# A change to a kernel

A Trainium2 kernel in raw Bass. Each change is traced through the code before it is run; then its result is given, and at the end why.

## The inputs

From the reference program:

~~~python
D_MODEL = 2048
BATCH = 1
SEQ = 256
DEPTH = 1
BRANCH_W = D_MODEL // 2
N_BRANCHES = 3
CONV_A_WIDTH = 31
ATT_PATTERNS = ((128, 1), (512, 4), (2048, 16))
ATT_GROUPS = len(ATT_PATTERNS)
ATT_HEADS = 8
ATT_HEAD_DIM = BRANCH_W // ATT_HEADS
ATT_W = ATT_GROUPS * ATT_HEADS * ATT_HEAD_DIM
ATT_BLOCK = 128
CONV_C_WIDTH = 3
OFF_Q = 2 * BRANCH_W
OFF_K = OFF_Q + ATT_W
OFF_V = OFF_K + ATT_W
OFF_C = OFF_V + ATT_W
OFF_G = OFF_C + 3 * BRANCH_W
N_IN = OFF_G + N_BRANCHES * D_MODEL
MOE_EXPERTS = 64
MOE_TOPK = 8
MOE_GROUPS = 8
MOE_TOPK_GROUPS = 4
MOE_FFN = D_MODEL // 8
MOE_SHARED_FFN = MOE_FFN
MOE_ROUTED_SCALE = 2.5
MOE_BLOCK = 128
LN_EPS = 1e-5
NEG_INF = -1e30
kernel_name = "hybrid_gated_conformer_dilated_shortconv_moe"
_drawn_inputs = setup_inputs
def setup_inputs(seed: int = 0) -> dict:
    key = jax.random.key(seed)
    ks = jax.random.split(key, 21)
    L, D, F = DEPTH, D_MODEL, MOE_FFN
    beta = (8.0 * DEPTH) ** -0.25
    def nrm(k, shape, scale):
        return jax.random.normal(k, shape, jnp.float32) * scale
    return {
        "x": nrm(ks[0], (BATCH, SEQ, D), 1.0),
        "w_in": nrm(ks[1], (L, D, N_IN), D ** -0.5),
        "conv_a_w": nrm(ks[2], (L, CONV_A_WIDTH, BRANCH_W), CONV_A_WIDTH ** -0.5),
        "conv_a_b": nrm(ks[3], (L, BRANCH_W), 0.01),
        "ln_a_g": 1.0 + nrm(ks[4], (L, BRANCH_W), 0.01),
        "ln_a_b": nrm(ks[5], (L, BRANCH_W), 0.01),
        "conv_c_w": nrm(ks[6], (L, CONV_C_WIDTH, BRANCH_W), CONV_C_WIDTH ** -0.5),
        "w_branch": nrm(ks[7], (L, N_BRANCHES, BRANCH_W, D), BRANCH_W ** -0.5),
        "w_out": nrm(ks[8], (L, D, D), D ** -0.5 * beta),
        "ln1_g": 1.0 + nrm(ks[9], (L, D), 0.01),
        "ln1_b": nrm(ks[10], (L, D), 0.01),
        "router_w": nrm(ks[11], (L, D, MOE_EXPERTS), D ** -0.5),
        "router_bias": nrm(ks[12], (L, MOE_EXPERTS), 0.01),
        "w_gate": nrm(ks[13], (L, MOE_EXPERTS, D, F), D ** -0.5),
        "w_up": nrm(ks[14], (L, MOE_EXPERTS, D, F), D ** -0.5),
        "w_down": nrm(ks[15], (L, MOE_EXPERTS, F, D), F ** -0.5 * beta),
        "ws_gate": nrm(ks[16], (L, D, MOE_SHARED_FFN), D ** -0.5),
        "ws_up": nrm(ks[17], (L, D, MOE_SHARED_FFN), D ** -0.5),
        "ws_down": nrm(ks[18], (L, MOE_SHARED_FFN, D), MOE_SHARED_FFN ** -0.5 * beta),
        "ln2_g": 1.0 + nrm(ks[19], (L, D), 0.01),
        "ln2_b": nrm(ks[20], (L, D), 0.01),
    }
def setup_inputs(seed=0):
    import zlib
    import numpy as np
    out = dict(_drawn_inputs(seed))
    spreads = {}
    factors = {'conv_a_b': 3.419, 'ln_a_g': 4.488, 'ln_a_b': 10.77, 'ln2_g': 33.893, 'ln2_b': 33.377}
    for name, (base, spread) in spreads.items():
        noise = np.random.default_rng([zlib.crc32(name.encode()), seed]).standard_normal(out[name].shape)
        drawn = base * np.exp(spread * noise) if base else spread * noise
        out[name] = __import__('jax').numpy.asarray(drawn.astype(out[name].dtype))
    for name, factor in factors.items():
        out[name] = (out[name] * factor).astype(out[name].dtype)
    return out
~~~

## The kernel

This version passes the check below. Parts that the changes do not touch are left out, as marked.

~~~python
from contextlib import ExitStack
import concourse.bass as bass
from concourse import mybir
P = 128
F32 = mybir.dt.float32
F32R = mybir.dt.float32r
I32 = mybir.dt.int32
U32 = mybir.dt.uint32
ACT = mybir.ActivationFunctionType
ALU = mybir.AluOpType
AX_X = mybir.AxisListType.X
KB = 1024
N_GROUPS_ATT = 3
# ... lines 14 to 25 left out
RING = 6
# ... lines 27 to 29 left out
        self.ring = j % 4
        self.bank = j % 2
        self.half = j % 2
        self.raw = (j // 2) % 2
        self.raw_count = base // 4 + (length // 4) * i + j // 4 + 1
        self.bank_count = base // 2 + (length // 2) * i + j // 2
        self.first = isinstance(i, int) and base + length * i + j < 4
        self.first_bank = isinstance(i, int) and base + length * i + j < 2
def build(nc, x, w_in, conv_a_w, conv_a_b, ln_a_g, ln_a_b, conv_c_w, w_branch, w_out, ln1_g, ln1_b,
          router_w, router_bias, w_gate, w_up, w_down, ws_gate, ws_up, ws_down, ln2_g, ln2_b, out):
    DEPTH, D, N_IN = w_in.shape
    assert DEPTH == 1
    TOK = x.shape[1]
    TT = TOK // P
    KT = D // P
    C = conv_a_w.shape[2]
    CT = C // P
    TAPS_A = conv_a_w.shape[1]
    TAPS_C = conv_c_w.shape[1]
    HEADS = CT
# ... lines 50 to 57 left out
    ALPHA = float((2.0 * DEPTH) ** 0.25)
# ... lines 59 to 61 left out
    MAX_JOBS = TOK * TOPK // SLOTS
    N_PAR = TAPS_A + 3 + TAPS_C
    HALF = HEADS // 2
    assert TT == 2 and KT == 16 and CT == 8 and FT == 2
    ctx = ExitStack()
    with ctx:
        base0 = -(-nc.sbuf_base // 32) * 32
        def at(name, shape, dt, kb):
            return nc.alloc_sbuf_tensor_at(name, shape, dt, offset=base0 + int(kb * KB))
        def sem(name):
            return ctx.enter_context(nc.semaphore(name))
        raw = [at(f"raw{r}", [P, 4096], F32, 16 * r) for r in range(2)]
        w_hi = at("w_hi", [P, 4, 2048], F32R, 32)
# ... lines 75 to 80 stand in the diff
        dist_mod = at("dist_mod", [P, 2, 2 * P], I32, 149)
        q_k = at("q_k", [P, 2 * N_GROUPS_ATT, HALF, TOK], F32, 128)
        q_t, k_t = q_k[:, 0:N_GROUPS_ATT, :, :], q_k[:, N_GROUPS_ATT:, :, :]
        v_rows = at("v_rows", [P, N_GROUPS_ATT, HALF, TT, P], F32, 152)
# ... lines 85 to 90 stand in the diff
        att_p = [at(f"att_p{r}", [P, N_GROUPS_ATT * 2 * P], F32, 180 + 3 * r) for r in range(2)]
        a_pad = at("a_pad", [P, CT, TAPS_A - 1 + TOK], F32, 188)
        c_pad = at("c_pad", [P, CT, TAPS_C - 1 + TOK], F32, 188)
        gated = [at(f"gated{r}", [P, 2, TOK], F32, 188 + 2 * r) for r in range(2)]
        p_t = [at("p_t0", [P, N_GROUPS_ATT, P], F32, 203), at("p_t1", [P, 2 * N_GROUPS_ATT, P], F32, 197)]
        mask = at("mask", [P, N_GROUPS_ATT, 2, P], F32, 200)
        a_sig = [at(f"a_sig{r}", [P, TOK], F32, 203 + r) for r in range(2)]
        a_sq = at("a_sq", [P, CT, TOK], F32, 197)
        gates = at("gates", [P, CT, TOK], F32, 197)
        par = at("par", [P, CT, N_PAR], F32, 205)
# ... lines 101 to 115 left out
        merged_hi = at("merged_hi", [P, KT, TOK], F32R, 96)
        merged_lo = at("merged_lo", [P, KT, TOK], F32R, 112)
# ... lines 118 to 120 left out
        ring = [at(f"ring{r}", [P, 2, 2048], F32, 16 * r) for r in range(RING)]
# ... lines 122 to 164 left out
        before = at("before", [P, P], F32, 205.75)
        ps_proj = [nc.alloc_psum_tensor(f"ps_proj{r}", [P, 512], F32) for r in range(2)]
        ps_s = [nc.alloc_psum_tensor(f"ps_s{r}", [P, 1024], F32) for r in range(2)]
        ps_t = nc.alloc_psum_tensor("ps_t", [P, 1024], F32)
        turn_ring = [ps_s[0][:, 0:512], ps_s[0][:, 512:1024]]
        x_ring = turn_ring + [ps_t[:, 0:512], ps_t[:, 512:1024]]
        turned_p = [ps_s[0][:, 512:1024], ps_t[:, 0:768]]
        attended = [ps_t[:, 768:768 + P], ps_t[:, 768 + P:768 + 2 * P]]
        y_bank = [ps_s[c // 2][:, c % 2 * 512:(c % 2 + 1) * 512] for c in range(4)]
        y_half = [ps_s[0], ps_s[1]]
        swing = [ps_t[:, 0:512], ps_t[:, 512:1024]]
        shared_bank = [ps_proj[0][:, :], ps_proj[1][:, :], swing[0], swing[1]]
# ... lines 177 to 188 left out
        sh_up_v = ws_up.rearrange("e (p t) f -> e p (t f)", p=P)
        sh_down_v = ws_down.rearrange("e (t p) c -> e p t c", p=P)
        s_x = [sem(f"s_x{tt}") for tt in range(TT)]
        s_par, s_const, s_residue, s_turned, s_xhi, s_xlo = map(sem, (
            "s_par", "s_const", "s_residue", "s_turned", "s_xhi", "s_xlo"))
        s_raw = [sem(f"s_raw{r}") for r in range(2)]
        s_hi, s_lo, s_mm = map(sem, ("s_hi", "s_lo", "s_mm"))
        s_ev = [sem(f"s_ev{r}") for r in range(2)]
        s_scored, s_masked, s_exp, s_norm, s_pturn, s_pt, s_av, s_att = map(sem, (
# ... lines 198 to 203 stand in the diff
            "s_xr", "s_lnp", "s_var", "s_std", "s_scaled"))
        s_hturn, s_tokact, s_tokdve, s_hhi, s_hlo, s_rw, s_logit, s_score, s_chosen, s_count, s_counted, s_tab, s_bias = map(
            sem, ("s_hturn", "s_tokact", "s_tokdve", "s_hhi", "s_hlo", "s_rw", "s_logit", "s_score", "s_chosen", "s_count",
                  "s_counted", "s_tab", "s_bias"))
        s_tokturn, s_shgu, s_shsig, s_shhid, s_shturn, s_shht, s_shd, s_shacc = map(sem, (
            "s_tokturn", "s_shgu", "s_shsig", "s_shhid", "s_shturn", "s_shht", "s_shd", "s_shacc"))
        s_w = [sem(f"s_w{r}") for r in range(RING)]
        s_jobw = [sem(f"s_jobw{r}") for r in range(RING)]
        s_unit, s_select, s_gathered, s_xt, s_wmm, s_slotw, s_gu, s_sig, s_hidden, s_hturned, s_ht = map(sem, (
            "s_unit", "s_select", "s_gathered", "s_xt", "s_wmm", "s_slotw", "s_gu", "s_sig", "s_hidden", "s_hturned", "s_ht"))
        s_spread, s_spreadt, s_down, s_yhi, s_ylo, s_comb, s_acc = map(sem, (
            "s_spread", "s_spreadt", "s_down", "s_yhi", "s_ylo", "s_comb", "s_acc"))
        s_ln2p, s_done, s_turned_par, s_par_t, s_jobs, s_jobsel = map(sem, (
            "s_ln2p", "s_done", "s_turned_par", "s_par_t", "s_jobs", "s_jobsel"))
        s_stats, s_centered = map(sem, ("s_stats", "s_centered"))
        s_out = [sem(f"s_out{tt}") for tt in range(TT)]
        s_shifted = [sem(f"s_shifted{tt}") for tt in range(TT)]
        s_pool, s_dve = map(sem, ("s_pool", "s_dve"))
        def seg(name, n, length, base):
            return {"name": name, "n": n, "len": length, "base": base, "unroll": name in ("aval", "cc")}
        segs, units = [], 0
        for name, n, length in (("qk0", 6, 4), ("v0", 3, 4), ("aval", CT // 4, 4), ("agate", CT // 4, 4),
                                ("qk1", 6, 4), ("v1", 3, 4), ("cc", CT // 4, 4), ("ch", CT // 4, 4),
                                ("cb", CT // 4, 4), ("gb", 6, 12), ("out", KT // 4, 4)):
# ... lines 228 to 231 left out
        def chunk(name, i, c):
            if name in ("qk0", "v0", "qk1", "v1"):
                first = {"qk": 0, "v0": 6, "v1": 6}[name if name in ("v0", "v1") else "qk"]
                col = OFF_Q + first * C + i * C + int(name[-1]) * (C // 2) + c * 256
            elif name == "aval":
                col = i * 512 + c * 256
            elif name == "agate":
                col = C + i * 512 + c * 256
            elif name in ("cb", "cc", "ch"):
                col = OFF_C + ("cb", "cc", "ch").index(name) * C + i * 512 + c * 256
            elif name == "gb" and c < 4:
                col = OFF_G + i * (D // 2) + c * 256
            elif name == "gb":
                return w_branch_v[:, bass.ds((i // 2) * CT, CT), bass.ds((i % 2) * (D // 2) + (c - 4) * 512, 512)]
            else:
                return w_out_v[:, :, bass.ds(i * 512 + c * 256, 256)]
            return w_in_v[:, :, bass.ds(col, 256)]
        def wide(name, j):
            return name == "gb" and j >= 8
        def raw_half(u, w):
            if w:
                return raw[u.raw][:, :].rearrange("p (t c) -> p t c", t=CT)[:, :, u.half * 256:u.half * 256 + 256]
            return raw[u.raw][:, :].rearrange("p (t c) -> p t c", t=KT)[:, :, u.half * P:u.half * P + P]
        def tiles(ring, u, w):
            return ring[:, u.ring, :].rearrange("p (t c) -> p t c", t=CT if w else KT)
        def by_pair(name):
# ... lines 258 to 265 stand in the diff
                def body(i, s=s, prev=prev):
                    for j in range(s["len"]):
                        u = Unit(s["base"], s["len"], i, j)
                        per_unit(s["name"], i, j, u)
                        if j >= 3:
                            evacuate(s["name"], i, j - 3, Unit(s["base"], s["len"], i, j - 3))
                        elif not (isinstance(i, int) and i == 0):
                            jj = s["len"] + j - 3
                            evacuate(s["name"], i - 1, jj, Unit(s["base"], s["len"], i - 1, jj))
                        elif prev is not None:
# ... lines 276 to 305 left out
        def evacuated(eng, name):
            for r in range(2):
                eng.wait_ge(s_ev[r], at_seg[name]["base"] // 2)
# ... lines 309 to 326 left out
        def _(sp):
            for tt in range(TT):
                sp.dma_start(x_rows[:, tt, :], x2[tt * P:(tt + 1) * P, :]).then_inc(s_x[tt], 16)
            for s in segs:
                def body(i, s=s):
                    for c in range(s["len"] // 2):
# ... lines 333 to 335 left out
                        if s["name"] == "gb" and c >= 4:
                            dst = raw[u.raw][:, :].rearrange("p (t c) -> p t c", t=CT)
                        else:
                            dst = raw[u.raw][:, :].rearrange("p (t c) -> p t c", t=KT)
                        sp.dma_start(dst, chunk(s["name"], i, c)).then_inc(s_raw[u.raw], 16)
# ... lines 341 to 347 left out
            sp.wait_ge(s_mm, units)
            sp.dma_start(ring[2][:, :, :], sh_down_v[0]).then_inc(s_w[2], 16)
# ... lines 350 to 375 left out
            for half in range(2):
                cols = slice(half * (D // 2), (half + 1) * (D // 2))
                sp.wait_ge(s_out[1], half + 1)
                sp.dma_start(out2[P:2 * P, cols], acc[:, 1, cols]).then_inc(s_done, 16)
            sp.wait_ge(s_done, 16 * 3)
        @block.gpsimd
        def _(pool):
            pool.memset(ident[:, :], 0.0).then_inc(s_pool, 1)
            pool.memset(ones[:, :], 1.0).then_inc(s_const, 1)
            pool.wait_ge(s_pool, pool_done(1))
            pool.affine_select(out=ident[:, :], in_=ident[:, :], compare_op=ALU.not_equal, fill=1.0, base=0,
                               pattern=[[-1, P]], channel_multiplier=1).then_inc(s_const, 1)
            pool.iota(dist[:, :], pattern=[[-1, 2 * P]], base=P, channel_multiplier=1).then_inc(s_const, 1)
            pool.memset(a_pad[:, :, 0:TAPS_A - 1], 0.0).then_inc(s_const, 1)
# ... lines 390 to 396 left out
            pool.affine_select(out=m, in_=m, compare_op=ALU.is_ge, fill=MASKED, base=0,
                               pattern=[[1, 2 * P]], channel_multiplier=-1).then_inc(s_const, 1)
            for j in range(CT):
                pool.wait_ge(s_asig, j + 1)
                row = a_pad[:, j, TAPS_A - 1:]
                pool.tensor_tensor(row, row, a_sig[j % 2][:, :], ALU.mult).then_inc(s_glu, 1)
            pool.wait_ge(s_conv, CT * TAPS_A)
            pool.memset(c_pad[:, :, 0:TAPS_C - 1], 0.0).then_inc(s_const, 1)
            pool.wait_ge(s_att, 4 * HALF)
            pool.memset(merged[:, :, :], 0.0).then_inc(s_pool, 1)
            pool.wait_ge(s_pool, pool_done(1))
            def add_branch(i, k):
                w = 4 * i + k
                pool.wait_ge(s_gated, w + 1)
                if not (isinstance(w, int) and w == 0):
                    pool.wait_ge(s_added, w)
                m = merged[:, bass.ds((i % 2) * CT + 2 * k, 2), :]
                pool.tensor_tensor(m, m, gated[k % 2][:, :, :], ALU.add).then_inc(s_added, 1)
# ... lines 415 to 419 left out
            pool.wait_ge(s_mm, BASE_OUT)
# ... lines 421 to 436 left out
            pool.tensor_tensor(acc[:, 0, :], acc[:, 0, :], ln2_gt[:, :], ALU.mult).then_inc(s_centered, 1)
            pool.wait_ge(s_centered, 2)
            pool.tensor_tensor(acc[:, 0, :], acc[:, 0, :], ln2_bt[:, :], ALU.add).then_inc(s_out[0], 1)
        @block.scalar
        def _(act):
            row = 0
            for v, k in ((conv_a_w[0], TAPS_A), (conv_a_b, 1), (ln_a_g, 1), (ln_a_b, 1), (conv_c_w[0], TAPS_C)):
                act.dma_start(par_rows[row:row + k, :], v).then_inc(s_par, 16)
                row += k
            for n in range(8):
                act.wait_ge(s_turned, n + 1)
                tt, t = n // 4, n % 4 * 4
                nc.scalar.activation(x_hi[:, t:t + 4, tt * P:(tt + 1) * P],
                                     x_ring[n % 4].rearrange("p (t c) -> p t c", t=4), ACT.Copy).then_inc(s_xhi, 1)
            def split(name, i, j, u):
                if u.half == 0:
                    act.wait_ge(s_raw[u.raw], 16 * u.raw_count)
                if not u.first:
                    act.wait_ge(s_mm, u.n - 3)
# ... lines 456 to 498 stand in the diff
                    w = N_GROUPS_ATT * P * (r + 1)
                    act.wait_ge(s_masked, n + 1)
                    nc.scalar.activation(att_p[r][:, 0:w], att_p[r][:, 0:w], ACT.Exp, bias=neg_max[r],
                                         accum_out=row_sum[r]).then_inc(s_exp, 1)
            def take_probs(half, head):
                for r in range(2):
                    n = 2 * (HALF * half + head) + r
                    act.wait_ge(s_pturn, n + 1)
                    if HALF * half + head:
                        act.wait_ge(s_av, HALF * half + head)
                    nc.scalar.activation(p_t[r][:, :, :],
                                         turned_p[r][:, 0:3 * (r + 1) * P].rearrange("p (a b) -> p a b", b=P),
                                         ACT.Copy).then_inc(s_pt, 1)
            def take_values(half, head):
                act.wait_ge(s_av, HALF * half + head + 1)
                for r in range(2):
                    nc.scalar.activation(branch[:, 1, HALF * half + head, r * P:(r + 1) * P], attended[r],
                                         ACT.Copy).then_inc(s_att, 1)
            def attend(half, w):
                if 7 <= w < 7 + HALF:
                    take_values(half, w - 7)
                if 6 <= w < 6 + HALF:
                    take_probs(half, w - 6)
                if 5 <= w < 5 + HALF:
                    exps(half, w - 5)
            def after(name, i, j):
                first = isinstance(i, int) and i == 0
                last = j == 3
                if name in ("aval", "cc"):
# ... lines 528 to 530 left out
                if first and last and name == "ch":
                    act.wait_ge(s_acent, 1)
                    nc.scalar.activation(a_sq[:, :, :], branch[:, 0, :, :], ACT.Square).then_inc(s_asq, 1)
                if first and last and name == "cb":
# ... lines 535 to 537 left out
                    for c in range(CT):
                        nc.scalar.activation(branch[:, 0, c, :], branch[:, 0, c, :], ACT.Silu,
                                             scale=par[:, c, TAPS_A + 1:TAPS_A + 2],
                                             bias=par[:, c, TAPS_A + 2:TAPS_A + 3]).then_inc(s_aout, 1)
                if name == "gb" and j == 6:
                    if first:
                        act.wait_ge(s_aout, CT)
                        evacuated(act, "gb")
                    nc.scalar.activation(branch_hi[:, :, :],
                                         branch[:, bass.ds(i // 2, 1), :, :].rearrange("p n t c -> p (n t) c"),
                                         ACT.Copy).then_inc(s_brhi, 1)
                if name == "out" and first and j in (0, 2):
                    act.wait_ge(s_added, 20 if j == 0 else 24)
                    for c in range(j, j + 2):
                        nc.scalar.activation(merged_hi[:, 4 * c:4 * c + 4, :], merged[:, 4 * c:4 * c + 4, :],
                                             ACT.Copy).then_inc(s_mhi, 1)
# ... lines 554 to 557 left out
            for tt in range(TT):
                act.wait_ge(s_shifted[tt], 1)
                nc.scalar.activation(h_turn[:, tt, :].rearrange("p (t q) -> p t q", t=KT),
                                     acc[:, tt, :].rearrange("p (q t) -> p t q", t=KT), ACT.Copy).then_inc(s_hturn, 1)
            for n in range(0, 8, 2):
                act.wait_ge(s_tokturn, n + 1)
                tt, t = n // 4, n % 4 * 4
                nc.scalar.activation(xt[:, t:t + 4, tt * P:(tt + 1) * P],
                                     tok_bank[n % 6].rearrange("p (t c) -> p t c", t=4), ACT.Copy).then_inc(s_tokact, 1)
            for tt in range(TT):
                act.wait_ge(s_hturn, tt + 1)
                nc.scalar.activation(h_hi[:, tt, :], h_turn[:, tt, :], ACT.Copy).then_inc(s_hhi, 1)
            act.wait_ge(s_logit, 1)
            nc.scalar.activation(scores[:, :, :], swing[0][:, 0:TT * E].rearrange("p (a e) -> p a e", a=TT),
                                 ACT.Sigmoid).then_inc(s_score, 1)
            def take_gathered(q, first):
                for t in range(first, first + 4):
                    act.wait_ge(s_gathered, 8 * q + t + 1)
                    nc.scalar.activation(xt[:, 2 * t:2 * t + 2, :].rearrange("p a c -> p (a c)"), swing[gather_swing(t)],
                                         ACT.Copy).then_inc(s_xt, 1)
            def silu(p, k):
# ... lines 579 to 581 left out
                nc.scalar.activation(gate_sig[:, :], ps_proj[k][:, 0:F], ACT.Silu).then_inc(s_sig, 1)
            def take_hidden(p):
                act.wait_ge(s_hturned, p + 1)
                nc.scalar.activation(ht[:, :, :], swing[0][:, 0:F].rearrange("p (f c) -> p f c", f=FT),
                                     ACT.Copy).then_inc(s_ht, 1)
            def take_spread(n):
                act.wait_ge(s_spread, n + 1)
                nc.scalar.activation(spread_t[:, :, :], swing[1].rearrange("p (k c) -> p k c", k=2),
                                     ACT.Copy).then_inc(s_spreadt, 1)
            def take_rows(p, k):
                act.wait_ge(s_down, p + 1)
                for half in range(2):
                    nc.scalar.activation(y_hi[k][:, half * 1024:(half + 1) * 1024], y_half[half][:, :],
                                         ACT.Copy).then_inc(s_yhi, 1)
            for tt in range(TT):
                act.wait_ge(s_shgu, 1)
                nc.scalar.activation(sh_hidden[tt][:, :], ps_proj[tt][:, 0:F], ACT.Silu).then_inc(s_shsig, 1)
            take_gathered(0, 0)
            act.wait_ge(s_shturn, 1)
            nc.scalar.activation(sh_ht[:, :, :], swing[0].rearrange("p (f c) -> p f c", f=FT), ACT.Copy).then_inc(s_shht, 1)
# ... lines 602 to 615 left out
            def one_job(i):
                for t in range(4):
                    act.wait_ge(s_gathered, 8 * QUADS + 4 * i + t + 1)
                    nc.scalar.activation(xt[:, 4 * t:4 * t + 4, 0:2 * SLOTS], swing[t % 2].rearrange("p (a c) -> p a c", a=4),
                                         ACT.Copy).then_inc(s_xt, 1)
                act.wait_ge(s_spread, QUADS + i + 1)
                nc.scalar.activation(spread_t[:, 0, :], swing[1][:, 0:TOK], ACT.Copy).then_inc(s_spreadt, 1)
# ... lines 623 to 630 left out
        def _(dve):
            dve.wait_ge(s_const, 4)
# ... lines 633 to 637 left out
            for g in (1, 2):
                nc.vector.tensor_scalar(mask[:, g, :, :].rearrange("p a b -> p (a b)"), dist_mod[:, g - 1, :], 1.0,
                                        MASKED, ALU.min, ALU.mult).then_inc(s_residue, 1)
            for n in range(8):
                dve.wait_ge(s_xhi, n + 1)
                tt, t = n // 4, n % 4 * 4
                nc.vector.tensor_tensor(x_lo[:, t:t + 4, tt * P:(tt + 1) * P],
                                        x_ring[n % 4].rearrange("p (t c) -> p t c", t=4),
                                        x_hi[:, t:t + 4, tt * P:(tt + 1) * P].bitcast(F32),
                                        ALU.subtract).then_inc(s_xlo, 1)
            def split(name, i, j, u):
                dve.wait_ge(s_hi, u.n + 1)
                w = wide(name, j)
# ... lines 651 to 669 stand in the diff
                        if k == 0:
                            ins = nc.vector.tensor_scalar(y, v, w, None, ALU.mult)
                        else:
                            ins = nc.vector.scalar_tensor_tensor(out=y, in0=v, scalar=w, in1=y, op0=ALU.mult, op1=ALU.add)
# ... lines 674 to 706 stand in the diff
                    if n == 0:
                        dve.wait_ge(s_const, 5)
                    dve.wait_ge(s_scored, n + 1)
                    if n >= 2:
                        dve.wait_ge(s_pturn, n - 1)
                    p = att_p[r][:, 0:3 * kt * P].rearrange("p (g k) -> p g k", g=N_GROUPS_ATT)
                    m = mask[:, :, 2 - kt:2, :].rearrange("p g a b -> p g (a b)")
                    nc.vector.tensor_tensor_reduce(p, ps_s[r][:, 0:3 * kt * P].rearrange("p (g k) -> p g k", g=N_GROUPS_ATT),
                                                   m, SCALE, NEG, ALU.add, ALU.max, row_max[r]).then_inc(s_dve, 1)
                    dve.wait_ge(s_dve, dve_done(1))
                    nc.vector.tensor_scalar(neg_max[r], row_max[r], -1.0, None, ALU.mult).then_inc(s_masked, 1)
                for r in range(2):
                    n, kt = 2 * (HALF * half + head) + r, r + 1
# ... lines 720 to 722 left out
                    nc.vector.tensor_scalar(att_p[r][:, 0:3 * kt * P], att_p[r][:, 0:3 * kt * P], row_rcp[r], None,
                                            ALU.mult).then_inc(s_norm, 1)
            def conv_tap(tap, const):
                if const and tap == 0:
                    dve.wait_ge(s_glu, CT)
                    dve.wait_ge(s_par_t, 2)
                else:
                    dve.wait_ge(s_conv, CT * tap)
                for c in range(CT):
                    v = a_pad[:, c, bass.ds(tap, TOK)]
                    w = par[:, c, bass.ds(tap, 1)]
                    y = branch[:, 0, c, :]
# ... lines 735 to 739 left out
            def after(name, i, j):
# ... lines 741 to 757 left out
                if first and j == 3 and name == "ch":
                    dve.wait_ge(s_asum, 1)
                    nc.vector.tensor_scalar(a_mean[:, :], ps_s[0][:, 0:TOK], 1.0 / C, None, ALU.mult).then_inc(s_dve, 1)
# ... lines 761 to 764 left out
                if first and j == 3 and name == "cb":
                    dve.wait_ge(s_asum, 2)
                    nc.vector.tensor_scalar(a_mean[:, :], ps_s[0][:, 512:512 + TOK], 1.0 / C, LN_EPS, ALU.mult,
                                            ALU.add).then_inc(s_avar, 1)
# ... lines 769 to 771 left out
                    nc.vector.tensor_tensor(branch[:, 0, :, :], branch[:, 0, :, :],
                                            a_mean[:, :].unsqueeze(1).to_broadcast([P, CT, TOK]),
                                            ALU.mult).then_inc(s_anorm, 1)
                if name == "gb" and j == 6:
                    dve.wait_ge(s_brhi, i + 1)
                    nc.vector.tensor_tensor(branch_lo[:, :, :],
                                            branch[:, bass.ds(i // 2, 1), :, :].rearrange("p n t c -> p (n t) c"),
                                            branch_hi[:, :, :].bitcast(F32), ALU.subtract).then_inc(s_brlo, 1)
# ... lines 780 to 797 left out
            nc.vector.tensor_scalar(var_eps, mean_var[:, :, 1], LN_EPS, None, ALU.add).then_inc(s_var, 1)
# ... lines 799 to 801 left out
            for tt in range(TT):
                step(nc.vector.scalar_tensor_tensor(out=acc[:, tt, :], in0=acc[:, tt, :], scalar=mean_var[:, tt, 0:1],
                                                    in1=ln_g[:, :], op0=ALU.subtract, op1=ALU.mult))
                nc.vector.scalar_tensor_tensor(out=acc[:, tt, :], in0=acc[:, tt, :], scalar=rstd[:, tt:tt + 1],
                                               in1=ln_b[:, :], op0=ALU.mult, op1=ALU.add).then_inc(s_shifted[tt], 1)
# ... lines 807 to 873 left out
            def select_quad(q, turned):
# ... lines 875 to 881 left out
                nc.vector.tensor_copy(quad_w[:, :, :], weight[:, :, bass.ds(4 * q, 4)]).then_inc(s_select, 1)
# ... lines 883 to 889 left out
            def product(p, k):
# ... lines 891 to 893 left out
                nc.vector.scalar_tensor_tensor(out=hidden[:, :], in0=ps_proj[k][:, F:2 * F], scalar=slot_w[:, k:k + 1],
                                               in1=gate_sig[:, :], op0=ALU.mult, op1=ALU.mult).then_inc(s_hidden, 1)
            def take_rows(p, k):
                for half in range(2):
                    dve.wait_ge(s_yhi, 2 * p + half + 1)
                    cols = slice(half * 1024, (half + 1) * 1024)
                    nc.vector.tensor_tensor(y_lo[k][:, cols], y_half[half][:, :], y_hi[k][:, cols].bitcast(F32),
                                            ALU.subtract).then_inc(s_ylo, 1)
            def add_up(n, tt):
                for c in range(4):
                    u = n + 4 * tt + c
                    dve.wait_ge(s_comb, u + 1)
                    cols = acc[:, tt, c * 512:(c + 1) * 512]
                    nc.vector.tensor_tensor(cols, swing[(c + tt) % 2], cols, ALU.add).then_inc(s_acc, 1)
            weights_of_tokens()
            select_quad(0, False)
            for tt in range(TT):
                dve.wait_ge(s_shsig, tt + 1)
                nc.vector.tensor_tensor(sh_hidden[tt][:, :], ps_proj[tt][:, F:2 * F], sh_hidden[tt][:, :],
                                        ALU.mult).then_inc(s_shhid, 1)
# ... lines 914 to 918 left out
            for c in range(4):
                cols = acc[:, 1, c * 512:(c + 1) * 512]
                nc.vector.scalar_tensor_tensor(out=cols, in0=cols, scalar=ALPHA, in1=shared_bank[c],
                                               op0=ALU.mult, op1=ALU.add).then_inc(s_shacc, 1)
            dve.wait_ge(s_shd, 2)
            for half in range(2):
                cols = acc[:, 0, half * 1024:(half + 1) * 1024]
                nc.vector.scalar_tensor_tensor(out=cols, in0=cols, scalar=ALPHA, in1=y_half[half][:, :],
                                               op0=ALU.mult, op1=ALU.add).then_inc(s_shacc, 1)
# ... lines 928 to 947 left out
            def one_job(i):
                dve.wait_ge(s_spread, QUADS + i)
                for a in range(2):
                    e = dve.value_load(job_expert[0:1, bass.ds(2 * i + a, 1)], min_val=0, max_val=E - 1)
                    first = dve.value_load(job_first[0:1, bass.ds(2 * i + a, 1)], min_val=0, max_val=TOK)
                    for tt in range(TT):
                        nc.vector.tensor_scalar(select[:, tt, a * SLOTS:(a + 1) * SLOTS],
                                                iota_slot[:, bass.ds(first, SLOTS)],
                                                slot_of[:, tt, bass.ds(e, 1)], None, ALU.is_equal).then_inc(s_jobsel, 1)
                    nc.vector.tensor_copy(quad_w[:, :, a:a + 1], weight[:, :, bass.ds(e, 1)]).then_inc(s_jobsel, 1)
# ... lines 958 to 968 left out
            for tt in range(TT):
# ... lines 970 to 972 left out
                nc.vector.tensor_scalar(var_eps[:, tt:tt + 1], mean_var[:, tt, 1:2], LN_EPS, None,
                                        ALU.add).then_inc(s_var, 1)
# ... lines 975 to 982 left out
            for half in range(2):
                cols = slice(half * (D // 2), (half + 1) * (D // 2))
                step(nc.vector.tensor_tensor(acc[:, 1, cols], acc[:, 1, cols], ln2_gt[:, cols], ALU.mult))
                nc.vector.tensor_tensor(acc[:, 1, cols], acc[:, 1, cols], ln2_bt[:, cols], ALU.add).then_inc(s_out[1], 1)
        @block.tensor
        def _(pe):
            pe.wait_ge(s_const, 2)
# ... lines 990 to 1000 left out
            def multiply(name, i, j, u):
                if by_pair(name) and j % 2 == 0:
                    return
                pe.wait_ge(s_lo, u.n + 1)
                if by_pair(name):
                    for r in range(2):
                        pe.wait_ge(s_ev[r], u.bank_count - 1)
                elif not u.first_bank:
# ... lines 1009 to 1045 stand in the diff
                    n = 2 * (HALF * half + head) + kt - 1
                    if n >= 2:
                        pe.wait_ge(s_masked, n - 1)
                    for g in range(N_GROUPS_ATT):
                        ins = pe.matmul(ps_s[kt - 1][:, g * kt * P:(g + 1) * kt * P],
                                        q_t[:, g, head, (kt - 1) * P:kt * P], k_t[:, g, head, 0:kt * P],
                                        start=True, stop=True)
                    ins.then_inc(s_scored, 1)
            def turn_probs(half, head):
                for kt in (1, 2):
                    n = 2 * (HALF * half + head) + kt - 1
                    pe.wait_ge(s_norm, n + 1)
                    if n >= 2:
                        pe.wait_ge(s_pt, n - 1)
                        pe.wait_ge(s_att, 2 * (HALF * half + head))
# ... lines 1061 to 1064 left out
            def values(half, head):
                pe.wait_ge(s_pt, 2 * (HALF * half + head) + 2)
                for kt in (1, 2):
                    for m in range(3 * kt):
                        ins = pe.matmul(attended[kt - 1], v_rows[:, m // kt, head, m % kt, :], p_t[kt - 1][:, m, :],
                                        start=(m == 0), stop=(m == 3 * kt - 1))
                ins.then_inc(s_av, 1)
            def channel_sum(src, col):
                for c in range(CT):
                    ins = pe.matmul(ps_s[0][:, col:col + TOK], ones[:, :], src[:, c, :], start=(c == 0), stop=(c == CT - 1))
# ... lines 1075 to 1082 left out
            def before_unit(name, w):
# ... lines 1084 to 1093 left out
                if name == "ch" and w == 0:
                    pe.wait_ge(s_conv, CT * TAPS_A)
# ... lines 1096 to 1151 left out
            pe.sem_inc(s_shgu, 1)
# ... lines 1153 to 1194 left out
            pe.sem_inc(s_unit, 1)
            def gate_up(p, j, k, landed, count):
# ... lines 1197 to 1205 left out
                if j == 3:
                    pe.wait_ge(s_unit, N_SHARED + 6 * p + 4)
                    pe.sem_inc(s_gu, 1)
# ... lines 1209 to 1216 left out
            def down(p, j, landed, count):
# ... lines 1218 to 1232 left out
                if j == 5:
                    pe.wait_ge(s_unit, N_SHARED + 6 * p + 6)
                    pe.sem_inc(s_down, 1)
# ... lines 1236 to 1363 left out
~~~

## The check

Each version is built for the chip and then run in the instruction-level simulator with its race detector on. The run must end, and the outputs must be finite and agree with the reference within bounds. A version can fail by a data race, a semaphore race, a deadlock, NaN or inf, wrong values, a read of memory that it has not written, or a refusal by the build. The simulator fills memory that was never written with NaN and refuses most reads of bytes that still belong to an earlier tile.

## Change 1, to the kernel above

~~~diff
--- before.py
+++ after.py
@@ -75,6 +75,8 @@
         w_lo = at("w_lo", [P, 4, 2048], F32R, 64)
         x_hi = at("x_hi", [P, KT, TOK], F32R, 96)
         x_lo = at("x_lo", [P, KT, TOK], F32R, 112)
+        w_both = at("w_both", [P, 2, 4, 2048], F32R, 32)
+        x_both = at("x_both", [P, 2, KT, TOK], F32R, 96)
         x_rows = at("x_rows", [P, TT, D], F32, 128)
         par_rows = at("par_rows", [N_PAR, C], F32, 144)
         dist = at("dist", [P, 2 * P], I32, 148)
@@ -85,6 +87,7 @@
         merged = at("merged", [P, KT, TOK], F32, 128)
         branch_hi = at("branch_hi", [P, CT, TOK], F32R, 144)
         branch_lo = at("branch_lo", [P, CT, TOK], F32R, 152)
+        branch_both = at("branch_both", [P, 2, CT, TOK], F32R, 144)
         a_mean = at("a_mean", [P, TOK], F32, 160)
         a_rstd = at("a_rstd", [P, TOK], F32, 161)
         branch = at("branch", [P, 3, CT, TOK], F32, 164)
@@ -198,6 +201,8 @@
             "s_scored", "s_masked", "s_exp", "s_norm", "s_pturn", "s_pt", "s_av", "s_att"))
         s_asig, s_glu, s_conv, s_asum, s_acent, s_asq, s_avar, s_astd, s_anorm, s_aout = map(sem, (
             "s_asig", "s_glu", "s_conv", "s_asum", "s_acent", "s_asq", "s_avar", "s_astd", "s_anorm", "s_aout"))
+        s_main, s_wmain, s_summed, s_gsig, s_chsum, s_cbsum, s_wsum, s_osum = map(sem, (
+            "s_main", "s_wmain", "s_summed", "s_gsig", "s_chsum", "s_cbsum", "s_wsum", "s_osum"))
         s_ctap, s_gated, s_added, s_brhi, s_brlo, s_mhi, s_mlo = map(sem, (
             "s_ctap", "s_gated", "s_added", "s_brhi", "s_brlo", "s_mhi", "s_mlo"))
         s_xr, s_lnp, s_var, s_std, s_scaled = map(sem, (
@@ -258,8 +263,13 @@
             return name in ("v0", "v1", "out")
         def pair_out(j):
             if j // 2 == 0:
-                return ps_s[0][:, 512 * (j % 2):512 * (j % 2) + 2 * P]
-            return ps_proj[j % 2][:, 0:2 * P]
+                return ps_s[0][:, 512 * (j % 2):512 * (j % 2) + 512]
+            return ps_proj[j % 2][:, :]
+        MAINS_BEFORE = {"qk0": 0, "v0": 24, "aval": 36, "qk1": 44, "v1": 68, "cc": 80}
+        def mains(name, i, j):
+            return MAINS_BEFORE[name] + 4 * i + j + 1
+        def wide_out(u):
+            return [ps_s[1], ps_t][u.bank][:, :].rearrange("p (h a c) -> p h a c", h=2, a=2)
         def stream(eng, per_unit, evacuate, after, before_last):
             prev = None
             for s in segs:
@@ -456,43 +466,41 @@
                 w = wide(name, j)
                 nc.scalar.activation(tiles(w_hi, u, w), raw_half(u, w), ACT.Copy).then_inc(s_hi, 1)
             def evacuate(name, i, j, u):
-                if name in ("ch", "cb", "out") or wide(name, j):
-                    return
-                act.wait_ge(s_mm, u.n + 1)
-                ps = ps_proj[u.bank][:, 0:TOK]
+                main = ps_proj[u.bank][:, 0:TOK]
                 if name in ("qk0", "qk1"):
                     both = q_k[:, bass.ds(i, 1), j, :]
-                    ins = nc.scalar.activation(both.rearrange("p a c -> p (a c)"), ps, ACT.Copy)
+                    act.wait_ge(s_mm, u.n + 1)
+                    nc.scalar.activation(both.rearrange("p a c -> p (a c)"), main, ACT.Copy).then_inc(s_main, 1)
                 elif name in ("v0", "v1"):
                     m = j // 2 * 2
                     dst = v_rows[:, bass.ds(i, 1), m:m + 2, j % 2, :].rearrange("p a h c -> p (a h) c")
-                    ins = nc.scalar.activation(dst, pair_out(j).rearrange("p (h c) -> p h c", h=2), ACT.Copy)
+                    act.wait_ge(s_mm, u.n + 1)
+                    nc.scalar.activation(dst, pair_out(j)[:, 0:2 * P].rearrange("p (h c) -> p h c", h=2),
+                                         ACT.Copy).then_inc(s_main, 1)
                 elif name == "aval":
                     dst = a_pad[:, bass.ds(4 * i + j, 1), TAPS_A - 1:].rearrange("p a c -> p (a c)")
                     if j == 0 and isinstance(i, int):
                         act.wait_ge(s_const, 4)
-                    ins = nc.scalar.activation(dst, ps, ACT.Copy)
+                    act.wait_ge(s_mm, u.n + 1)
+                    nc.scalar.activation(dst, main, ACT.Copy).then_inc(s_main, 1)
                 elif name == "agate":
-                    n = 4 * i + j
-                    if not (isinstance(n, int) and n < 2):
-                        act.wait_ge(s_glu, n - 1)
-                    ins = nc.scalar.activation(a_sig[j % 2][:, :], ps, ACT.Sigmoid)
-                    ins.then_inc(s_asig, 1)
-                    act.wait_ge(s_asig, n + 1)
-                    act.sem_inc(s_ev[u.bank], 1)
-                    return
+                    act.wait_ge(s_summed, 4 * i + j + 1)
+                    nc.scalar.activation(a_sig[j % 2][:, :], a_sig[j % 2][:, :], ACT.Sigmoid).then_inc(s_asig, 1)
                 elif name == "cc":
                     if j == 0 and isinstance(i, int):
                         act.wait_ge(s_const, 6)
                     dst = c_pad[:, bass.ds(4 * i + j, 1), TAPS_C - 1:].rearrange("p a c -> p (a c)")
-                    ins = nc.scalar.activation(dst, ps, ACT.Copy)
-                else:
-                    if j == 0 and not (isinstance(i, int) and i == 0):
-                        act.wait_ge(s_gated, 4 * i)
-                    elif j == 0:
-                        act.wait_ge(s_aout, CT)
-                    ins = nc.scalar.activation(gates[:, j, :], ps, ACT.Sigmoid)
-                ins.then_inc(s_ev[u.bank], 1)
+                    act.wait_ge(s_mm, u.n + 1)
+                    nc.scalar.activation(dst, main, ACT.Copy).then_inc(s_main, 1)
+                elif name == "gb" and j < 8:
+                    act.wait_ge(s_summed, CT * (i + 1) + j + 1)
+                    nc.scalar.activation(gates[:, j, :], gates[:, j, :], ACT.Sigmoid).then_inc(s_gsig, 1)
+                elif name == "gb":
+                    w = 4 * i + j - 8
+                    if not (isinstance(w, int) and w < 2):
+                        act.wait_ge(s_added, w - 1)
+                    act.wait_ge(s_mm, u.n + 1)
+                    nc.scalar.activation(gated[j % 2][:, :, :], wide_out(u)[:, :, 0, :], ACT.Copy).then_inc(s_wmain, 1)
             def exps(half, head):
                 for r in range(2):
                     n = 2 * (HALF * half + head) + r
@@ -651,19 +659,46 @@
                 nc.vector.tensor_tensor(tiles(w_lo, u, w), raw_half(u, w), tiles(w_hi, u, w).bitcast(F32),
                                         ALU.subtract).then_inc(s_lo, 1)
             def evacuate(name, i, j, u):
-                if not (name in ("ch", "cb", "out") or wide(name, j)):
-                    return
                 dve.wait_ge(s_mm, u.n + 1)
-                if name == "ch":
+                ps = ps_proj[u.bank]
+                rest = ps[:, TOK:2 * TOK]
+                both_sums = ps[:, :].rearrange("p (a c) -> p c a", a=2)
+                if name in ("qk0", "qk1"):
+                    both = q_k[:, bass.ds(i, 1), j, :].rearrange("p a c -> p (a c)")
+                    dve.wait_ge(s_main, mains(name, i, j))
+                    nc.vector.tensor_tensor(both, rest, both, ALU.add).then_inc(s_ev[u.bank], 1)
+                elif name in ("v0", "v1"):
+                    m = j // 2 * 2
+                    dst = v_rows[:, bass.ds(i, 1), m:m + 2, j % 2, :].rearrange("p a h c -> p (a h) c")
+                    dve.wait_ge(s_main, mains(name, i, j))
+                    nc.vector.tensor_tensor(dst, pair_out(j)[:, 2 * P:4 * P].rearrange("p (h c) -> p h c", h=2), dst,
+                                            ALU.add).then_inc(s_ev[u.bank], 1)
+                elif name == "aval":
+                    dst = a_pad[:, bass.ds(4 * i + j, 1), TAPS_A - 1:].rearrange("p a c -> p (a c)")
+                    dve.wait_ge(s_main, mains(name, i, j))
+                    nc.vector.tensor_tensor(dst, rest, dst, ALU.add).then_inc(s_ev[u.bank], 1)
+                elif name == "agate":
+                    n = 4 * i + j
+                    if not (isinstance(n, int) and n < 2):
+                        dve.wait_ge(s_glu, n - 1)
+                    nc.vector.tensor_reduce(a_sig[j % 2][:, :], both_sums, AX_X, ALU.add).then_inc(s_summed, 1)
+                    dve.wait_ge(s_summed, n + 1)
+                    dve.sem_inc(s_ev[u.bank], 1)
+                elif name == "cc":
+                    dst = c_pad[:, bass.ds(4 * i + j, 1), TAPS_C - 1:].rearrange("p a c -> p (a c)")
+                    dve.wait_ge(s_main, mains(name, i, j))
+                    nc.vector.tensor_tensor(dst, rest, dst, ALU.add).then_inc(s_ev[u.bank], 1)
+                elif name == "ch":
                     n = 4 * i + j
                     if j == 0 and isinstance(i, int):
                         evacuated(dve, "ch")
-                        dve.wait_ge(s_const, 6)
                         dve.wait_ge(s_pturn, 4 * HALF)
+                    y = branch[:, 2, bass.ds(n, 1), :].rearrange("p a c -> p (a c)")
+                    nc.vector.tensor_reduce(y, both_sums, AX_X, ALU.add).then_inc(s_ev[u.bank], 1)
+                    dve.wait_ge(s_ev[u.bank], u.bank_count + 1)
                     dst = c_pad[:, bass.ds(n, 1), TAPS_C - 1:].rearrange("p a c -> p (a c)")
-                    nc.vector.tensor_tensor(dst, ps_proj[u.bank][:, 0:TOK], dst, ALU.mult).then_inc(s_ev[u.bank], 1)
-                    dve.wait_ge(s_ev[u.bank], u.bank_count + 1)
-                    y = branch[:, 2, bass.ds(n, 1), :].rearrange("p a c -> p (a c)")
+                    nc.vector.tensor_tensor(dst, y, dst, ALU.mult).then_inc(s_chsum, 1)
+                    dve.wait_ge(s_chsum, n + 1)
                     for k in range(TAPS_C):
                         v = c_pad[:, bass.ds(n, 1), k:k + TOK].rearrange("p a c -> p (a c)")
                         w = par[:, bass.ds(n, 1), TAPS_A + 3 + k:TAPS_A + 4 + k].rearrange("p a c -> p (a c)")
@@ -674,33 +709,50 @@
                         ins.then_inc(s_ctap, 1)
                         dve.wait_ge(s_ctap, n * TAPS_C + k + 1)
                 elif name == "cb":
-                    y = branch[:, 2, bass.ds(4 * i + j, 1), :].rearrange("p a c -> p (a c)")
-                    nc.vector.tensor_tensor(y, ps_proj[u.bank][:, 0:TOK], y, ALU.mult).then_inc(s_ev[u.bank], 1)
+                    n = 4 * i + j
+                    if j == 0 and isinstance(i, int):
+                        dve.wait_ge(s_att, 4 * HALF)
+                    elif not (isinstance(n, int) and n < 2):
+                        dve.wait_ge(s_cbsum, n - 1)
+                    y = branch[:, 2, bass.ds(n, 1), :].rearrange("p a c -> p (a c)")
+                    nc.vector.tensor_reduce(a_sig[j % 2][:, :], both_sums, AX_X, ALU.add).then_inc(s_ev[u.bank], 1)
+                    dve.wait_ge(s_ev[u.bank], u.bank_count + 1)
+                    nc.vector.tensor_tensor(y, a_sig[j % 2][:, :], y, ALU.mult).then_inc(s_cbsum, 1)
                 elif name == "out":
                     if j == 0 and isinstance(i, int):
                         dve.wait_ge(s_xr, 16)
                     cols = acc[:, j % 2, bass.ds(512 * i + 2 * P * (j // 2), 2 * P)]
-                    nc.vector.scalar_tensor_tensor(out=cols, in0=cols, scalar=ALPHA, in1=pair_out(j),
-                                                   op0=ALU.mult, op1=ALU.add).then_inc(s_ev[u.bank], 1)
+                    sums = pair_out(j)
+                    nc.vector.scalar_tensor_tensor(out=cols, in0=cols, scalar=ALPHA, in1=sums[:, 0:2 * P],
+                                                   op0=ALU.mult, op1=ALU.add).then_inc(s_osum, 1)
+                    dve.wait_ge(s_osum, 4 * i + j + 1)
+                    nc.vector.tensor_tensor(cols, sums[:, 2 * P:4 * P], cols, ALU.add).then_inc(s_ev[u.bank], 1)
                     if j == 3:
                         for r in range(2):
                             dve.wait_ge(s_ev[r], u.bank_count + 1)
                         for tt in range(TT):
                             nc.vector.bn_stats(stats[:, tt, bass.ds(i, 1), :].rearrange("p a b -> p (a b)"),
                                                acc[:, tt, bass.ds(512 * i, 512)]).then_inc(s_stats, 1)
+                elif not wide(name, j):
+                    if j == 0 and not (isinstance(i, int) and i == 0):
+                        dve.wait_ge(s_gated, 4 * i)
+                    elif j == 0:
+                        dve.wait_ge(s_aout, CT)
+                    n = CT * (i + 1) + j
+                    nc.vector.tensor_reduce(gates[:, j, :], both_sums, AX_X, ALU.add).then_inc(s_summed, 1)
+                    dve.wait_ge(s_summed, n + 1)
+                    dve.sem_inc(s_ev[u.bank], 1)
                 else:
                     k = j - 8
                     w = 4 * i + k
-                    if not (isinstance(w, int) and w < 2):
-                        dve.wait_ge(s_added, w - 1)
+                    g = gated[k % 2][:, :, :]
+                    dve.wait_ge(s_wmain, w + 1)
+                    nc.vector.tensor_tensor(g, wide_out(u)[:, :, 1, :], g, ALU.add).then_inc(s_wsum, 1)
+                    dve.wait_ge(s_wsum, w + 1)
+                    dve.sem_inc(s_ev[u.bank], 1)
                     if k == 0:
-                        dve.wait_ge(s_ev[0], u.bank_count)
-                        dve.wait_ge(s_ev[1], u.bank_count)
-                    nc.vector.tensor_tensor(gated[k % 2][:, :, :].rearrange("p a c -> p (a c)"), ps_proj[u.bank][:, :],
-                                            gates[:, 2 * k:2 * k + 2, :].rearrange("p a c -> p (a c)"),
-                                            ALU.mult).then_inc(s_gated, 1)
-                    dve.wait_ge(s_gated, w + 1)
-                    dve.sem_inc(s_ev[u.bank], 1)
+                        dve.wait_ge(s_gsig, CT * (i + 1))
+                    nc.vector.tensor_tensor(g, g, gates[:, 2 * k:2 * k + 2, :], ALU.mult).then_inc(s_gated, 1)
             def softmax(half, head):
                 for r in range(2):
                     n, kt = 2 * (HALF * half + head) + r, r + 1
@@ -1009,37 +1061,35 @@
                     pe.wait_ge(s_ev[u.bank], u.bank_count)
                 w = wide(name, j)
                 hi, lo = tiles(w_hi, u, w), tiles(w_lo, u, w)
-                ps = ps_proj[u.bank]
                 if w:
                     if j == 8:
                         pe.wait_ge(s_brlo, i + 1)
                     for half in range(2):
-                        n = 0
+                        sums = wide_out(u)[:, half, :, :]
+                        cols = slice(half * P, (half + 1) * P)
                         for t in range(CT):
-                            for a, b in ((hi, branch_hi), (hi, branch_lo), (lo, branch_hi)):
-                                ins = pe.matmul(ps[:, half * TOK:(half + 1) * TOK], a[:, t, half * P:(half + 1) * P],
-                                                b[:, t, :], start=(n == 0), stop=(n == 3 * CT - 1))
-                                n += 1
+                            pe.matmul(sums, hi[:, t, cols], branch_both[:, :, t, :], start=(t == 0), stop=False)
+                            ins = pe.matmul(sums[:, 0, :], lo[:, t, cols], branch_hi[:, t, :], start=False,
+                                            stop=(t == CT - 1))
                 elif by_pair(name):
-                    hi, lo = (a[:, u.ring - 1:u.ring + 1, :].rearrange("p r (t c) -> p r t c", t=KT) for a in (w_hi, w_lo))
+                    hi = w_hi[:, u.ring - 1:u.ring + 1, :].rearrange("p r (t c) -> p r t c", t=KT)
+                    both = w_both[:, :, u.ring - 1:u.ring + 1, :].rearrange("p a r (t c) -> p a r t c", t=KT)
                     m_hi, m_lo = (merged_hi, merged_lo) if name == "out" else (x_hi, x_lo)
                     if name == "out" and j == 1 and isinstance(i, int):
                         pe.wait_ge(s_mlo, 4)
                     for tt in range(TT):
-                        n = 0
+                        sums = pair_out(j - 1 + tt)
                         for t in range(KT):
-                            for a, b in ((m_hi, hi), (m_hi, lo), (m_lo, hi)):
-                                ins = pe.matmul(pair_out(j - 1 + tt), a[:, t, tt * P:(tt + 1) * P], b[:, :, t, :],
-                                                start=(n == 0), stop=(n == 3 * KT - 1))
-                                n += 1
+                            pe.matmul(sums, m_hi[:, t, tt * P:(tt + 1) * P], both[:, :, :, t, :], start=(t == 0), stop=False)
+                            ins = pe.matmul(sums[:, 0:2 * P], m_lo[:, t, tt * P:(tt + 1) * P], hi[:, :, t, :], start=False,
+                                            stop=(t == KT - 1))
                     ins.then_inc(s_mm, 2)
                     return
                 else:
-                    n = 0
+                    sums = ps_proj[u.bank]
                     for t in range(KT):
-                        for a, b in ((hi, x_hi), (hi, x_lo), (lo, x_hi)):
-                            ins = pe.matmul(ps[:, 0:TOK], a[:, t, :], b[:, t, :], start=(n == 0), stop=(n == 3 * KT - 1))
-                            n += 1
+                        pe.matmul(sums[:, :], hi[:, t, :], x_both[:, :, t, :], start=(t == 0), stop=False)
+                        ins = pe.matmul(sums[:, 0:TOK], lo[:, t, :], x_hi[:, t, :], start=False, stop=(t == KT - 1))
                 ins.then_inc(s_mm, 1)
             def scores_of(half, head):
                 for kt in (1, 2):
~~~

### Trace

1. Hunks in order.
   - Aliases: `w_both` at 32 KB, `x_both` at 96 and `branch_both` at 144.
   - Eight new semaphores.
   - `pair_out` widens to 512 columns. `mains` gives counts on `s_main`. `wide_out` uses `ps_s[1]` and `ps_t`.
   - ACT `evacuate` copies or applies a sigmoid, signalling `s_main`, `s_asig`, `s_gsig` and `s_wmain`.
   - DVE `evacuate` now handles every unit and owns `s_ev`. It drops its `s_const` 6 wait and borrows `a_sig` in `cb`.
   - PE issues one 512-column and one 256-column product per contraction tile.

2. Do the aliases match? `w_hi` is 4*2048*4 = 32 KB at 32, with `w_lo` at 64. `x_hi` is 16*256*4 = 16 KB at 96, with `x_lo` at 112. `branch_hi` is 8 KB at 144, with `branch_lo` at 152. The second index of each alias is therefore exactly the low tensor. PE waits `s_lo` at `u.n + 1`, and `s_brlo` for the branch, before reading. Closed.

3. Arithmetic of a normal unit. `hi` times `x_both[:, :, t, :]` fills columns 0:256 with hi·x_hi and 256:512 with hi·x_lo. `lo`·`x_hi` then goes to 0:256. All three terms are present. Only t=0 has `start=True`, over the full 512 columns. The Trainium skill says a later matmul without `first_mm` adds where the bit is set. The right half never gets `stop=True`; the PSUM page says `last_mm` has no observable effect on hardware. Each output is 2 KB, one bank.

4. Pair units: `both[:, :, :, t, :]` has free dims 2, 2, 128, so 512 columns: m_hi·hi, then m_hi·lo. `m_lo`·`hi` joins the first 256. `pair_out(0)` and `pair_out(1)` are the two banks of `ps_s[0]`; `pair_out(2)` and `pair_out(3)` are `ps_proj`. These are the banks used before, with only more columns. The `bank_count - 1` wait leaves one earlier pair open, and that pair lies in the other two banks; before the first `out` pair the open units are wide ones, in `ps_s[1]` and `ps_t`.

5. Wide units: bank 0 gives `ps_s[1]`, bank 1 gives `ps_t`. Each half is one bank, with a=0 main and a=1 rest. Attention used both tensors. `pool.wait_ge(s_att, 4 * HALF)` precedes the `merged` work, and DVE passes `s_att` 16 in `cb`, before the splits that `gb` units need. PE follows those through `s_lo`. Closed.

6. Counts. `s_main`: qk0 24, v0 12 (36), aval 8 (44), qk1 24 (68), v1 12 (80), then cc. The dictionary agrees. `s_summed`: agate reaches 8. `gb` i=0 j=0 waits 9, i=0 j=7 waits 16, and i=5 j=7 waits 56, with DVE counting the same. `s_gsig` reaches 8(i+1) before k=0. `s_wmain` and `s_wsum` are w+1, from 1 to 24. `s_osum` is 4i+j+1, from 1 to 16. Each new semaphore is incremented by one engine.

7. Same-bank reads by ACT and DVE? In copied units DVE waits `s_main` or `s_wmain` before its add, so ACT has completed. In agate, ch, cb and narrow gb only DVE reads PSUM. `s_ev` comes with or after the last read. `both_sums` is one PSUM input of shape [P,256,2], reduced over the last axis. It is fp32 and legal on VectorE.

8. Does Pool read a complete `a_pad` row? Row n is finished by DVE, signalling `s_ev[n%2]`. Agate n uses the same bank, so PE waited for that count. Then come `s_mm`, `s_summed`, `s_asig` and Pool. Ordered.

9. Removed `s_const` 6 on DVE: the `c_pad` halo comes from Pool. ACT still waits 6 before its first cc copy, and DVE waits that copy's `s_main`. Closed transitively.

10. `a_sig` spans 203 to 205 and `p_t[0]` spans 203 to 204.5. DVE, not ACT, is now the first to write `a_sig[0]` at agate 0. Is PE finished with `p_t[0]`? DVE evacuates that unit after its split of agate 3, which waits ACT's `s_hi`. If ACT has passed the last `take_values` (step w=10), which waits `s_av`, before that split (w=11), the chain holds. The call positions of `attend` are left out in part; the printed offsets 5, 6 and 7 fit it. Agate n≥2 waits `s_glu` n-1, covering Pool's read of the same buffer.

11. `cb` scratch: `a_sq` spans 197 to 205, so `a_sig` is its tiles 6 and 7. DVE writes at cb 0 after `s_mm` of that unit. If PE's second `channel_sum` precedes unit cb 0, in-order matmul completion covers it. The issuing line is left out. `p_t[0]` is covered by the new `s_att` 16. Most rewrites wait `s_cbsum` n-1, and the product waits `s_ev` at `bank_count + 1` for its RAW.

12. The result of `cb` is now signalled by `s_cbsum`, while `s_ev` fires one instruction earlier. The ACT reader of `branch[:, 2]` runs at gb i=4. By then ACT has waited `s_mm` of units needing DVE's much later `s_lo`, and the skill calls VectorE strict FIFO. DVE's own read at i=4 follows many waits on its own later increments. No overlap is visible.

13. Deadlock: ACT's agate sigmoid n waits DVE's sum n. DVE needs the split at n+3, which ACT issued earlier, and `s_glu` n-1, which needs sigmoid n-2. No cycle. One more place exists: `conv_tap` tap 0 waits `s_glu` CT = 8 on DVE, and DVE itself now sums agate 5, 6 and 7 at qk1 steps j=0, 1, 2. A tap issued in `after` of qk1 j=0 would wait for agate 6 and 7 that the same queue has not reached. A first tap after j=2 or later would be safe. The calls of `conv_tap` are left out, so this is unresolved.

14. `gated` (188 to 192) is written by ACT over old `c_pad`. ACT waits `s_mm` of the wide unit, behind DVE splits issued after the waited `s_ctap`. Later trips wait `s_added` w-1. DVE's add and product are separated by `s_wsum`. For `gates`, rewriting waits `s_gated` 4i. The two-step `out` sum waits `s_osum`.

15. The printed lines show no certain fault. The riskiest new access is DVE's write of `a_sig` over `p_t[0]` and `a_sq`, closed by the `s_hi` wait in `split` and by `dve.wait_ge(s_att, 4 * HALF)` with the `s_mm` wait. The largest remaining risk is a hang at `dve.wait_ge(s_glu, CT)`, depending on unprinted placement. The forecast is a pass.

Verdict before the run: it passes the check (chance of passing: 64 in 100).

### Result

The version read memory that it had not written, or went out of bounds.

~~~text
RuntimeError: Attempt to read data for sbuf tensor x_both_56 (id: 13) accessed memory that's potentially conflicting with
  - x_hi_53 (line 70, 
~~~

## Trying a fix

The message, cut after "(line 70,", says a read through `x_both` met bytes belonging to `x_hi`. `x_hi`, `x_lo` and `x_both` are three separate allocations: ACT writes the first, DVE the second, and nothing writes the third. The addresses agree: 96 KB plus 16 KB is 112 KB. Yet PE's first `pe.matmul(sums[:, :], hi[:, t, :], x_both[:, :, t, :], ...)` names a tensor that owns none of the written bytes. Step 2 proved layout and order, not ownership. The change's `x_both = at(...)` line set this off; `w_both` and `branch_both` repeat it. Writers and readers must share one tensor, as `q_t` and `k_t` do as views of `q_k`. Making the high and low names views repairs every writer and reader at the allocation and keeps the joined matmuls, whereas changing each use would touch many lines.

~~~diff
--- before.py
+++ after.py
@@ -72,10 +72,8 @@
             return ctx.enter_context(nc.semaphore(name))
         raw = [at(f"raw{r}", [P, 4096], F32, 16 * r) for r in range(2)]
-        w_hi = at("w_hi", [P, 4, 2048], F32R, 32)
-        w_lo = at("w_lo", [P, 4, 2048], F32R, 64)
-        x_hi = at("x_hi", [P, KT, TOK], F32R, 96)
-        x_lo = at("x_lo", [P, KT, TOK], F32R, 112)
         w_both = at("w_both", [P, 2, 4, 2048], F32R, 32)
+        w_hi, w_lo = w_both[:, 0, :, :], w_both[:, 1, :, :]
         x_both = at("x_both", [P, 2, KT, TOK], F32R, 96)
+        x_hi, x_lo = x_both[:, 0, :, :], x_both[:, 1, :, :]
         x_rows = at("x_rows", [P, TT, D], F32, 128)
         par_rows = at("par_rows", [N_PAR, C], F32, 144)
@@ -86,7 +84,6 @@
         v_rows = at("v_rows", [P, N_GROUPS_ATT, HALF, TT, P], F32, 152)
         merged = at("merged", [P, KT, TOK], F32, 128)
-        branch_hi = at("branch_hi", [P, CT, TOK], F32R, 144)
-        branch_lo = at("branch_lo", [P, CT, TOK], F32R, 152)
         branch_both = at("branch_both", [P, 2, CT, TOK], F32R, 144)
+        branch_hi, branch_lo = branch_both[:, 0, :, :], branch_both[:, 1, :, :]
         a_mean = at("a_mean", [P, TOK], F32, 160)
         a_rstd = at("a_rstd", [P, TOK], F32, 161)
~~~

Every write of a high or low half now lands in the same tensor that the joined matmul reads, at the same addresses and with the same total space. All printed uses only slice, rearrange or bitcast, which views allow. The first fault hid everything later: the unprinted placement of `conv_tap` may still hang on `s_glu`, the reuse of `a_sig` rests partly on left-out lines, and the race detector might treat the strided `w_both` read too broadly. A pass is moderately likely. Chance of passing: 66 in 100.

The patched version passed the check.

The pass confirms that the ownership conflict is gone; nothing was run on a chip. The patch alters no address, access or wait, so the program does the same as before and only the check is quiet, by its own rule. It gives up no overlap and no part of the change. All three printed groups were mended, but only `x_both` was named by the message; the other two views were not tested alone. The feared hang and false race did not appear.

## Why change 1 failed

The deciding rule comes from the check and its message: bytes belong to the allocation through which they were written, and most reads of them through another allocation, this matmul's among them, are refused, even at equal addresses. Before the change PE read each half under the name its writer used, so no operand spanned two allocations.

A chip would not be harmed by this. The two 16 KB halves are exactly those of the joined operand. DVE waits `s_xhi` and writes the low half; its weight splits, later in the same FIFO queue, signal `s_lo`, and PE waits for that (chip: not run).

The trace in hindsight. Step 2 went wrong. It tested the three aliases by bytes and by the `s_lo` and `s_brlo` waits, then wrote "Closed". That settles layout and order, but not under which allocation the bytes were written.

The check's stated refusal of bytes that belong to an earlier tile, the separate `at(...)` calls and the PE operands were all printed, and were enough before the run. Step 15 was therefore wrong that "The printed lines show no certain fault", and it named `a_sig` as the riskiest access.

Step 13's possible hang at `dve.wait_ge(s_glu, CT)` does not occur: the patched version leaves those lines alone and passes. The counts in step 6 hold.

To carry over. When a change adds a fixed-address allocation over existing tensors and reads their bytes through it, check which allocation's name the writers use. Under this checker, for most reads the bytes must be written through the tensor that is read or through a view of it, even when the addresses and waits agree.
